# A change to a kernel

A Trainium2 kernel in Tile for eight cores. Each change is traced through the code before it is run; then its result is given, and at the end why.

## The inputs

From the reference program:

~~~python
D_MODEL = 1024
BATCH = 1
SEQ = 1024
DEPTH = 2
CTX_LEN = 256
GRID_W = 64
GMLP_HEADS = 4
GMLP_HEAD_DIM = 64
GMLP_CHUNK = 128
W_A = GMLP_HEADS * GMLP_HEAD_DIM
DIFF_HEADS = 4
DIFF_HEAD_DIM = 64
DIFF_V_DIM = 2 * DIFF_HEAD_DIM
W_B = DIFF_HEADS * DIFF_V_DIM
CONV_GROUPS = 4
CONV_GROUP_DIM = 64
CONV_WIDTH = 3
W_C = CONV_GROUPS * CONV_GROUP_DIM
D_MIX = W_A + W_B + W_C
D_IN = 3 * W_A + 4 * W_B + 4 * W_C
KV_START = 3 * W_A + W_B
KV_END = KV_START + 2 * W_B
Q_BLOCK = 128
ROPE_BASE = 10000.0
ROPE_PAIRS = DIFF_HEAD_DIM // 4
EPS = 1e-6
kernel_name = "hybrid_parallel_heads_dit_trunk"
_drawn_inputs = setup_float32
def setup_float32(seed: int = 0) -> dict:
    key = jax.random.key(0)
    ks = jax.random.split(key, 24)
    f32 = jnp.float32
    nrm = lambda k, shape, s: jax.random.normal(k, shape, f32) * s
    return {
        "x": nrm(ks[0], (BATCH, SEQ, D_MODEL), 1.0),
        "c": nrm(ks[1], (BATCH, D_MODEL), 1.0),
        "ctx": nrm(ks[2], (BATCH, CTX_LEN, D_MODEL), 1.0),
        "c_ctx": nrm(ks[3], (D_MODEL,), 1.0),
        "w_mod": nrm(ks[4], (DEPTH, D_MODEL, 3 * D_MODEL), 0.5 * D_MODEL ** -0.5),
        "b_mod": nrm(ks[5], (DEPTH, 3 * D_MODEL), 0.02),
        "norm_g": 1.0 + nrm(ks[6], (DEPTH, D_MODEL), 0.02),
        "w_in": nrm(ks[7], (DEPTH, D_MODEL, D_IN), D_MODEL ** -0.5),
        "w_out": nrm(ks[8], (DEPTH, D_MIX, D_MODEL), D_MIX ** -0.5),
        "sgu_norm_g": 1.0 + nrm(ks[9], (DEPTH, W_A), 0.02),
        "sgu_w": nrm(ks[10], (DEPTH, GMLP_HEADS, GMLP_CHUNK, GMLP_CHUNK), GMLP_CHUNK ** -0.5),
        "sgu_b": 1.0 + nrm(ks[11], (DEPTH, GMLP_HEADS, GMLP_CHUNK), 0.02),
        "lambda_q1": nrm(ks[12], (DEPTH, DIFF_HEAD_DIM), 0.1),
        "lambda_k1": nrm(ks[13], (DEPTH, DIFF_HEAD_DIM), 0.1),
        "lambda_q2": nrm(ks[14], (DEPTH, DIFF_HEAD_DIM), 0.1),
        "lambda_k2": nrm(ks[15], (DEPTH, DIFF_HEAD_DIM), 0.1),
        "subln_g": 1.0 + nrm(ks[16], (DEPTH, DIFF_V_DIM), 0.02),
        "conv_w": nrm(ks[17], (DEPTH, CONV_WIDTH, W_C), CONV_WIDTH ** -0.5),
        "conv_b": nrm(ks[18], (DEPTH, W_C), 0.02),
        "final_g": 1.0 + nrm(ks[19], (D_MODEL,), 0.02),
    }
def setup_float32(seed=0):
    import zlib
    import numpy as np
    out = dict(_drawn_inputs(seed))
    spreads = {}
    factors = {'ctx': 2.97,
     'norm_g': 6.203,
     'sgu_norm_g': 64.0,
     'sgu_b': 64.0,
     'lambda_q1': 7.455,
     'lambda_k1': 5.764,
     'lambda_q2': 6.372,
     'lambda_k2': 8.0,
     'subln_g': 64.0,
     'conv_b': 63.278,
     'final_g': 8.046}
    for name, (base, spread) in spreads.items():
        noise = np.random.default_rng([zlib.crc32(name.encode()), seed]).standard_normal(out[name].shape)
        drawn = base * np.exp(spread * noise) if base else spread * noise
        out[name] = __import__('jax').numpy.asarray(drawn.astype(out[name].dtype))
    for name, factor in factors.items():
        out[name] = (out[name] * factor).astype(out[name].dtype)
    return out
def setup_inputs():
    return {k: jnp.asarray(v).astype(jnp.bfloat16) for k, v in setup_float32(0).items()}
~~~

## The kernel

This version passes the check below. Parts that the changes do not touch are left out, as marked.

~~~python
import math
import numpy as np
import concourse.bass as bass
import concourse.tile as tile
from concourse import mybir
from concourse.libnrt import PhysicalAddress, get_dma_mask_from_physical, logical_to_physical_core_id
F32 = mybir.dt.float32
BF16 = mybir.dt.bfloat16
ACTF = mybir.ActivationFunctionType
ALU = mybir.AluOpType
AX = mybir.AxisListType
P = 128
NC = 8
D = 1024
KT = 8
TL = 128
TC = 32
T = TL + TC
DEPTH = 2
EPS = 1e-6
WINDOW = 3
WBUFS = 8
ALL8 = ("core_a", "core_b", "hbm")
GROUPS = [list(range(NC))]
COL_Q, COL_K, COL_V = 768, 1280, 1792
COL_U, COL_AV, COL_AZ = 0, 256, 512
COL_BZ, COL_CB, COL_CC, COL_CX, COL_CZ = 2304, 2816, 3072, 3328, 3584
KV_K, KV_V, KV_VC, KV_N = 0, 640, 1152, 1280
def input_shard_spec():
    return {
        "x": (None, ALL8, None),
        "ctx": (None, ALL8, None),
        "w_mod": (None, None, ALL8),
        "b_mod": (None, ALL8),
    }
def _rope_table():
    inv = 10000.0 ** (-np.arange(16, dtype=np.float32) / 16.0)
    tab = np.zeros((NC, P, 2, TL), np.float32)
    tok = np.arange(NC * TL)
    row, col = (tok // 64).astype(np.float32), (tok % 64).astype(np.float32)
    for d in range(P):
        dd = d % 64
        axis, half, pair = dd // 32, (dd % 32) // 16, dd % 16
        ang = ((row if axis == 0 else col) * inv[pair]).astype(np.float32)
        tab[:, d, 0, :] = np.cos(ang).reshape(NC, TL)
        tab[:, d, 1, :] = (np.sin(ang) * (-1.0 if half == 0 else 1.0)).reshape(NC, TL)
    return tab
SHUF = [(i + 16) % 32 for i in range(32)]
def kernel(tc, ins, outs):
    with (
        tc.sbuf_pool(name="const", bufs=1) as cp,
        tc.sbuf_pool(name="wts", bufs=1) as wp,
        tc.sbuf_pool(name="work", bufs=1) as sp,
        tc.psum_pool(name="psS", bufs=2) as psS,
        tc.psum_pool(name="psW", bufs=2) as psW,
        tc.manual_schedule(),
    ):
        _body(tc, ins, outs, cp, wp, sp, psS, psW)
def _sel_table():
    sel = np.zeros((DEPTH * 4, DEPTH, 2, P), np.float32)
    for l in range(DEPTH):
        for ct in range(2):
            for hh in range(2):
                sel[l * 4 + 2 * ct + hh, l, ct, hh * 64 : hh * 64 + 64] = 1.0
    return sel.reshape(DEPTH * 4, DEPTH * 2 * P).astype(mybir.dt.np(BF16))
def _body(tc, ins, outs, cp, wp, sp, psS, psW):
    nc = tc.nc
    pe, dve, act, pool, sync = nc.tensor, nc.vector, nc.scalar, nc.gpsimd, nc.sync
    I32 = mybir.dt.int32
    out = outs[0]
    rope_d = nc.inline_tensor(_rope_table(), name="rope_tab")
    sel_d = nc.inline_tensor(_sel_table(), name="sel_tab")
    halo_d = [nc.dram_tensor(f"halo_d{l}", [NC + 2, 4, 256], F32) for l in range(DEPTH)]
    gate_d = nc.dram_tensor("gate_d", [16, P], F32)
    vnc_d = nc.dram_tensor("vnc_d", [NC * TC, 256], BF16)
    def wbank(dt=F32):
        return psW.tile([P, 512 if dt == F32 else 1024], dt, name="wb", tag="w")
    def stile(name, dt=F32):
        return psS.tile([P, 1536 if dt == F32 else 3072], dt, name=name, tag="S")
    def rsqrt16(eng, y, x):
        shp = list(x.shape)
        n = int(np.prod(shp[1:]))
        t = sp.tile([P, n], F32, name="nwt", tag="nwt%d" % n, bufs=2)
        t = t[0 : shp[0], :]
        eng.tensor_scalar(y.bitcast(I32), x.bitcast(I32), -0.5, float(0x5F3759DF), ALU.mult, ALU.add)
        for c in (3.0, 12.0):
            if n == 1:
                eng.tensor_scalar(t, y, x, y, ALU.mult, ALU.mult)
                eng.tensor_scalar(y, t, -c, y, ALU.add, ALU.mult)
            else:
                eng.tensor_tensor(t, y, y, ALU.mult)
                eng.tensor_tensor(t, t, x, ALU.mult)
                if eng is pool:
                    eng.tensor_scalar(t, t, -c, None, ALU.add)
                    eng.tensor_tensor(y, t, y, ALU.mult)
                else:
                    eng.scalar_tensor_tensor(y, t, -c, y, ALU.add, ALU.mult)
    def rsqrt1(eng, y, x):
        rsqrt16(eng, y, x)
        eng.tensor_scalar(y, y, 1.0 / 16, None, ALU.mult)
# ... lines 101 to 103 left out
    def after(i, j):
        tc.add_manual_dep(
            i.ins, j.ins.name,
            mybir.DependencyInfo(mybir.DependencyClass.Sync, mybir.DependencyReason.DATA),
            reason="weight stream order",
        )
    def wdma(dst, src):
        i = sync.dma_start(out=dst, in_=src)
        w = win[0]
        if len(stream) >= w:
            after(i, stream[-w])
        if gate_on:
            after(i, gate_on.pop())
        stream.append(i)
    def warm(n, w=512):
        pw_ = wbank()
        for _ in range(n):
            pe.matmul(pw_[:, 0:w], ones[:], warmsrc[:, 0:w], start=True, stop=True)
    qz = cp.tile([P, 2, 4, T], BF16, name="qz")
    wt = {}
    def load_w(l, name, c0, n=512, into=None, off=0, mid=None):
        if name == "cz":
            t = wp.tile([P, KT, 256], BF16, name=f"w_{name}{l}", tag="wcz")
        elif into is None:
            t = wp.tile([P, KT, 512], BF16, name=f"w_{name}{l}", tag="wbig", bufs=WBUFS)
# ... lines 129 to 138 left out
    def load_wmod(l):
        t = wp.tile([P, KT, 384], BF16, name=f"wmod{l}", tag="wmod")
        for a in range(2):
            wdma(t[:, 4 * a : 4 * a + 4, :], ins["w_mod"][l, a * 512 : a * 512 + 512, :].rearrange("(k p) c -> p k c", p=P))
        return t
    def load_wout(l):
        t = wp.tile([P, KT, D], BF16, name=f"wout{l}", tag="wout")
        for a in range(4):
            wdma(t[:, 2 * a : 2 * a + 2, :], ins["w_out"][l, a * 256 : a * 256 + 256, :].rearrange("(k p) c -> p k c", p=P))
        wt[(l, "out")] = t
    cvec = cp.tile([16, P], BF16, name="cvec")
    sync.dma_start(out=cvec[0:8, :], in_=ins["c"][:, :].rearrange("o (k p) -> (o k) p", p=P))
    act.dma_start(out=cvec[8:16, :], in_=ins["c_ctx"][:].rearrange("(k p) -> k p", p=P))
    wmod = [load_wmod(0), None]
    xin = sp.tile([P, D], BF16, name="xin")
    act.dma_start(out=xin[:], in_=ins["x"][0])
    cin = sp.tile([TC, D], BF16, name="cin")
    act.dma_start(out=cin[:], in_=ins["ctx"][0])
    vec1 = cp.tile([22, P], BF16, name="vec1")
    identf = cp.tile([P, P], F32, name="identf")
# ... lines 159 to 165 left out
    ident = cp.tile([P, P], BF16, name="ident")
    ones = cp.tile([P, P], BF16, name="ones")
    onesf = cp.tile([P, P], F32, name="onesf")
    epst = cp.tile([P, 1], F32, name="epst")
    junk = cp.tile([P, 1], F32, name="junk")
    zt = cp.tile([4, 256], F32, name="zt")
    lrhs = cp.tile([P, 2, DEPTH], F32, name="lrhs")
    dve.memset(ones[:], 1.0)
    warmsrc = cp.tile([P, 512], BF16, name="warmsrc")
    dve.memset(warmsrc[:], 0.0)
    dve.memset(onesf[:], 1.0)
    dve.memset(epst[:], EPS)
# ... lines 178 to 182 left out
    modrow = [cp.tile([6, P], F32, name=f"modrow{l}") for l in range(DEPTH)]
    modall = [cp.tile([48, P], F32, name=f"modall{l}") for l in range(DEPTH)]
    mc0 = tc.collective(replica_groups=GROUPS, shared_outs=[modall[0][:]], sems=1)
    mcc = mc0.__enter__()
    vec2 = cp.tile([34, P], BF16, name="vec2")
# ... lines 188 to 191 left out
    for i, n in enumerate(["lambda_q1", "lambda_k1", "lambda_q2", "lambda_k2"]):
        pool.dma_start(out=vec2[30 + i : 31 + i, :], in_=ins[n][:, :].rearrange("l d -> (l d)").unsqueeze(0))
    pool.dma_start(out=vec2[0:8, :], in_=ins["final_g"][:].rearrange("(k p) -> k p", p=P))
    pv = wbank(BF16)
    pe.transpose(pv[:, 0:16], cvec[:], ident[0:16, 0:16])
    cs = cp.tile([P, 16], F32, name="cs")
    dve.tensor_copy(cs[:], pv[:, 0:16])
    ce = cp.tile([P, 16], F32, name="ce")
    act.activation(ce[:], cs[:], ACTF.Exp, scale=-1.0)
    dve.tensor_scalar(ce[:], ce[:], 1.0, None, ALU.add)
    dve.reciprocal(ce[:], ce[:])
    silc = cp.tile([P, 2, KT], BF16, name="silc")
    dve.tensor_tensor(silc[:].rearrange("p a k -> p (a k)"), ce[:], cs[:], ALU.mult)
    act.activation(junk[:], epst[:], ACTF.Sqrt)
    V1 = cp.tile([P, 22], F32, name="V1")
    V2 = cp.tile([P, 34], F32, name="V2")
    modT = [cp.tile([P, 24, 2], F32, name=f"modT{l}") for l in range(DEPTH)]
    amul = [cp.tile([P, KT, 2], F32, name=f"amul{l}") for l in range(DEPTH)]
    def mod_mm(l):
        pm = wbank()
        for j in range(3):
            for k in range(KT):
                pe.matmul(
                    pm[:, 2 * j : 2 * j + 2], wmod[l][:, k, j * P : (j + 1) * P], silc[:, :, k],
                    start=(k == 0), stop=(k == KT - 1),
                )
        return pm
    def mod_rows(l, pm):
        mod_c(l, pm)
        return mod_t(l)
    mcs = {}
    def mod_c(l, pm):
        mc = mcs[l] = cp.tile([P, 3, 2], F32, name=f"mc{l}")
        dve.tensor_tensor(
            mc[:], pm[:, 0:6].rearrange("p (j c) -> p j c", c=2),
            V1[:, 16 + 3 * l : 19 + 3 * l].unsqueeze(2).to_broadcast([P, 3, 2]), ALU.add,
        )
    def mod_t(l):
        mc = mcs[l]
        pr = wbank()
        pe.transpose(pr[0:6, 0:P], mc[:].rearrange("p j c -> p (j c)"), identf[:])
        return dve.tensor_copy(modrow[l][:], pr[0:6, 0:P])
    def mod_finish(l):
        pm = wbank()
        pe.transpose(pm[:, 0:48], modall[l][:], identf[0:48, 0:48])
        dve.tensor_copy(modT[l][:].rearrange("p t c -> p (t c)"), pm[:, 0:48])
        dve.scalar_tensor_tensor(
            amul[l][:], modT[l][:, 8:16, :], 1.0, V1[:, l * 8 : l * 8 + 8].unsqueeze(2).to_broadcast([P, KT, 2]),
            ALU.add, ALU.mult,
        )
    xT = sp.tile([P, KT, T], F32, name="xT")
# ... lines 243 to 252 left out
    sq = sp.tile([P, KT, T], BF16, name="sq")
    sd = sp.tile([P, T], F32, name="sd")
    rstd = sp.tile([P, T], F32, name="rstd")
    xr = sp.tile([P, KT, T], F32, name="xr")
# ... lines 257 to 262 left out
    def ssq_to_rstd(n):
        pss = wbank()
        for k in range(KT):
            pe.matmul(pss[:, 0:n], ones[:], sq[:, k, 0:n], start=(k == 0), stop=(k == KT - 1))
        act.activation(sd[:, 0:n], pss[:, 0:n], ACTF.Sqrt, bias=epst[:], scale=1.0 / D)
        dve.reciprocal(rstd[:, 0:n], sd[:, 0:n])
# ... lines 269 to 272 left out
    ssq_to_rstd(T)
    warm(4)
    dve.tensor_tensor(xr[:, :, TL:T], xc_, rstd[:, TL:T].unsqueeze(1).to_broadcast([P, KT, TC]), ALU.mult)
    for k in range(KT):
        dve.tensor_tensor(xr[:, k, 0:TL], xl[:, k, :], rstd[:, 0:TL], ALU.mult)
# ... lines 278 to 280 left out
    hcw = cp.tile([P, 20], F32, name="hcw")
    sub = cp.tile([P, DEPTH], F32, name="sub")
    nlam = cp.tile([P, DEPTH], F32, name="nlam")
    def setup_vectors(pv2):
        dve.tensor_copy(V2[:], pv2[:, 0:34])
        dve.tensor_scalar(hcw[:], V2[:, 8:28], 0.5, None, ALU.mult)
        for l in range(DEPTH):
            dve.tensor_scalar(
# ... lines 289 to 296 left out
    lex = cp.tile([P, 2 * DEPTH], F32, name="lex")
    def setup_lambda_mm():
        pl = wbank()
        pe.matmul(pl[:, 0:4], onesf[:], lrhs[:].rearrange("p a l -> p (a l)"), start=True, stop=True)
        act.activation(lex[:], pl[:, 0:4], ACTF.Exp)
    def setup_lambda():
        dve.tensor_tensor(nlam[:], lex[:, DEPTH : 2 * DEPTH], lex[:, 0:DEPTH], ALU.subtract)
        for l in range(DEPTH):
            dve.tensor_scalar(nlam[:, l : l + 1], nlam[:, l : l + 1], -lam_init[l], None, ALU.add)
    gate_on.append(mrow)
    load_w(0, "v", COL_V)
    ropet = cp.tile([P, 2, TL], F32, name="ropet")
    pid_s = sync.partition_id()
    wdma(ropet[:], rope_d[bass.ds(pid_s, 1)].rearrange("o p a t -> (o p) a t"))
    load_w(0, "q", COL_Q)
    wsr = cp.tile([P, DEPTH * 4, P], BF16, name="wsr")
    wsc = cp.tile([TC, 4, P], BF16, name="wsc")
    poff = (pid_s % 4) * TC
    sgub = cp.tile([8, P], BF16, name="sgub")
    sgubc = cp.tile([4, TC], BF16, name="sgubc")
    selb = cp.tile([8, DEPTH * 2 * P], BF16, name="selb")
    wdma(wsr[:], ins["sgu_w"][:, :, :, :].rearrange("l h p q -> p (l h) q"))
    load_w(0, "uv", COL_U)
    sync.dma_start(out=wsc[:], in_=ins["sgu_w"][0, :, bass.ds(poff, TC), :].rearrange("h p q -> p h q"))
    sync.dma_start(out=sgubc[:], in_=ins["sgu_b"][0, :, bass.ds(poff, TC)])
    load_w(0, "ccx", COL_CC)
    act.dma_start(out=sgub[:], in_=ins["sgu_b"][:, :, :].rearrange("l h p -> (l h) p"))
# ... lines 324 to 329 left out
    def load_rest():
        wmod[1] = load_wmod(1)
        for l in range(DEPTH):
            sync.dma_start(out=halo_d[l][0], in_=zt[:])
            sync.dma_start(out=halo_d[l][NC + 1], in_=zt[:])
    wsT = cp.tile([P, DEPTH * 4, P], BF16, name="wsT")
    wscT = cp.tile([P, 4, TC], BF16, name="wscT")
    bsb = cp.tile([P, DEPTH * 2, P], BF16, name="bsb")
    bsc = cp.tile([P, 2, TC], BF16, name="bsc")
    def setup_sgu(ps):
# ... lines 340 to 346 left out
        for i in range(4):
            pe.matmul(ps[:, i * P : (i + 1) * P], selb[:, i * P : (i + 1) * P], sgub[:], start=True, stop=True)
        for ct in range(2):
            pe.matmul(ps[:, 768 + ct * TC : 768 + (ct + 1) * TC], selb[0:4, ct * P : (ct + 1) * P], sgubc[:], start=True, stop=True)
        return pv2
    def setup_sgu_out(ps):
        pw, pw2 = ps[:, 1024:1536].bitcast(BF16), ps[:, 512:768].bitcast(BF16)
        act.copy(wsT[:].rearrange("p i q -> p (i q)"), pw)
        act.copy(wscT[:].rearrange("p i q -> p (i q)"), pw2[:, 0 : 4 * TC])
        act.mul(bsb[:].rearrange("p i q -> p (i q)"), ps[:, 0:512], 0.5)
        act.mul(bsc[:].rearrange("p i q -> p (i q)"), ps[:, 768 : 768 + 2 * TC], 0.5)
    for l in range(DEPTH):
        upd = l < DEPTH - 1
        TT = T if upd else TL
        h = sp.tile([P, KT, T], BF16, name="h")
# ... lines 362 to 366 left out
        hc = sp.tile([P, KT, TC], F32, name="hc")
        cb_ = lambda ap: ap.to_broadcast([P, KT, TC])
        if l > 0:
            pool.tensor_tensor(hc[:], xT[:, :, TL:T], cb_(amul[l][:, :, 1:2]), ALU.mult)
            pool.tensor_tensor(hc[:], hc[:], cb_(rstd[:, TL:T].unsqueeze(1)), ALU.mult)
        else:
            pool.tensor_tensor(hc[:], xr[:, :, TL:T], cb_(amul[l][:, :, 1:2]), ALU.mult)
        pool.tensor_tensor(h[:, :, TL:T], hc[:], cb_(modT[l][:, 0:8, 1:2]), ALU.add)
        dh = (0, 3, 6) if l > 0 else (4, 5, 6, 7)
        def h_dve(k):
            dve.tensor_scalar(
                h[:, k, 0:TL], xr[:, k, 0:TL], amul[l][:, k, 0:1], modT[l][:, k, 0:1], ALU.mult, ALU.add
            )
        for k in range(KT):
# ... lines 381 to 384 left out
            elif k in dh:
                h_dve(k)
            if k not in dh:
                act.activation(
                    h[:, k, 0:TL], xr[:, k, 0:TL], ACTF.Identity, bias=modT[l][:, k, 0:1], scale=amul[l][:, k, 0:1]
                )
        if l > 0:
            xg = wp.tile([P, 2, D], F32, name="xg", tag="wbig", bufs=WBUFS)
# ... lines 393 to 395 left out
            fg = sp.tile([P, D], BF16, name="fg", tag="sq")
        kkl = sp.tile([P, NC, 640], BF16, name=f"kkg{l}", tag="kkg")
        vvl = sp.tile([P, NC, 640], BF16, name=f"vvg{l}", tag="vvg")
# ... lines 399 to 403 left out
        def proj(dst, w, ntok=T, tok0=0):
            for c in range(w.shape[2] // P):
                for k in range(KT):
                    pe.matmul(
                        dst(c), w[:, k, c * P : (c + 1) * P], h[:, k, tok0 : tok0 + ntok],
                        start=(k == 0), stop=(k == KT - 1),
                    )
        def pair(ps, n):
            return lambda c: ps[:, (c // 2) * 512 + (c % 2) * T : (c // 2) * 512 + (c % 2) * T + n]
        def v3(ps, o):
            return ps[:, o : o + 2 * T].rearrange("p (c t) -> p c t", t=T)
        kks = sp.tile([P, 640], BF16, name="kks")
        kvs = sp.tile([P, 640], BF16, name="kvs")
        def rope(ps, dst, scale, eng):
            ksh = sp.tile([P, 2, TL], F32, name="ksh", bufs=2)
            dve.stream_shuffle(ksh[:], ps[:, :, 0:TL], SHUF)
            t1 = sp.tile([P, 2, TL], F32, name="t1", bufs=2)
            dve.scalar_tensor_tensor(
                t1[:], ps[:, :, 0:TL], scale, ropet[:, 0:1, :].to_broadcast([P, 2, TL]), ALU.mult, ALU.mult
            )
            t2 = sp.tile([P, 2, TL], F32, name="t2", bufs=2)
            dve.scalar_tensor_tensor(
                t2[:], ksh[:], scale, ropet[:, 1:2, :].to_broadcast([P, 2, TL]), ALU.mult, ALU.mult
            )
            if eng is dve:
                eng.tensor_tensor(dst[:, :, 0:TL], t1[:], t2[:], ALU.add)
            else:
                for m in range(2):
                    r_ = slice(m * 64, m * 64 + 64)
                    eng.tensor_tensor(qz[r_, m, dst, 0:TL], t1[r_], t2[r_], ALU.add)
        ks = kks[:].rearrange("p (h t) -> p h t", t=T)
        pk = [wbank(), wbank()]
        dk, wk = lambda c: pk[c // 2][:, (c % 2) * T : (c % 2) * T + T], wt[(l, "k")]
        for k in range(KT):
            for c in range(2):
# ... lines 439 to 451 left out
        def send_k():
            cc.remote_dma_broadcast_einops(kkl[:], kks[:], remote_sem=cc.sems[0], repeat="R p f -> S p R f")
        if not upd:
            send_k()
        pvv = stile("pvv")
        for k in range(KT):
            pe.matmul(pvv[:, 0:512], h[:, k, 0:TL], wt[(l, "v")][:, k, :], start=(k == 0), stop=(k == KT - 1))
        proj(lambda c: pvv[:, 512 + c * TC : 512 + (c + 1) * TC], wt[(l, "v")], TC, TL)
        act.copy(kvs[:, 0:512], pvv[:, 0:512])
        vcopy = act.copy(kvs[:, 512:640], pvv[:, 512:640])
# ... lines 462 to 464 left out
        def send_v():
            cc.remote_dma_broadcast_einops(vvl[:], kvs[:], remote_sem=cc.sems[-1], repeat="R p f -> S p R f")
        if True:
            if not upd:
                send_v()
            pq = [wbank(), wbank()]
            proj(lambda c: pq[c // 2][:, (c % 2) * T : (c % 2) * T + TT], wt[(l, "q")], TT)
            for b in range(2):
                ps = v3(pq[b], 0)
# ... lines 474 to 485 left out
            if upd:
                for k in range(KT):
                    pe.matmul(pu[0:TC, 512:768], h[:, k, TL:T], wt[(l, "uv")][:, k, 256:512], start=(k == 0), stop=(k == KT - 1))
            proj(lambda c: pu[:, 1024 + c * T : 1024 + c * T + TT], wt[(l, "uv")][:, :, 0:256], TT)
            if upd:
                send_k()
            vn = sp.tile([P, 256], BF16, name="vn")
            gss = sp.tile([P, 2], F32, name="gss")
            gsq = sp.tile([P, 256], BF16, name="gsq")
            vnc = sp.tile([TC, 256], BF16, name="vnc")
            gv = sp.tile([P, 2, 256], F32, name="gv")
            rs_ = sp.tile([P, 4], F32, name="rs_")
# ... lines 498 to 502 left out
            for col, (src, np_) in srcs:
                act.activation(gsq[0:np_, :], gv[0:np_, col, :], ACTF.Square, accum_out=gss[0:np_, col : col + 1])
            dve.tensor_scalar(rs_[:, 0:nv], gss[:, 0:nv], 1.0 / 256, EPS, ALU.mult, ALU.add)
            rsqrt16(dve, rs_[:, 2 : 2 + nv], rs_[:, 0:nv])
            def vn_out():
                dve.tensor_scalar(vn[:], gv[:, 0, :], rs_[:, 2:3], 1.0 / 16, ALU.mult, ALU.mult)
# ... lines 509 to 511 left out
            gu = sp.tile([P, 2, T], F32, name="gu")
            act.activation(gu[:, :, 0:TT], v3(pu, 1024)[:, :, 0:TT], ACTF.Gelu_apprx_tanh)
            act.activation(junk[:], epst[:], ACTF.Exp)
            if upd:
                cc.remote_dma_broadcast_einops(vnc_d[:, :], vnc[:], remote_sem=cc.sems[2], repeat="R p f -> S (R p) f")
            tb = sp.tile([P, 2, 164], F32, name="tb")
            for j, w in [(0, 1), (129, 2)] + ([(163, 1)] if upd else []):
                dve.memset(tb[:, :, j : j + w], 0.0)
            pc = stile("pc")
            proj(pair(pc, TT), wt[(l, "ccx")], TT)
            ccs = sp.tile([P, 2, T], F32, name="ccs")
            pcc, pcx = v3(pc, 0), v3(pc, 512)
            act.copy(ccs[:, :, 0:TT], pcc[:, :, 0:TT])
            dve.tensor_tensor(tb[:, :, 1 : 1 + TL], pcx[:, :, 0:TL], ccs[:, :, 0:TL], ALU.mult)
            ed = sp.tile([P, 2, 4], F32, name="ed")
            dve.tensor_copy(ed[:, :, 0:2], tb[:, :, 1:129:127])
            if upd:
                dve.tensor_tensor(tb[:, :, 131 : 131 + TC], pcx[:, :, TL:T], ccs[:, :, TL:T], ALU.mult)
                dve.tensor_copy(ed[:, :, 2:4], tb[:, :, 131:163:31])
            else:
                dve.memset(ed[:, :, 2:4], 0.0)
        def edges():
            pe_ = wbank()
            for c in range(2):
                pe.transpose(pe_[0:4, c * P : (c + 1) * P], ed[:, c, :], identf[:])
            edr = sp.tile([4, 256], F32, name="edr")
            dve.tensor_copy(edr[:], pe_[0:4, 0:256])
            cc.remote_dma_broadcast_einops(
                halo_d[l][1 : NC + 1].rearrange("r e f -> (r e) f"), edr[:], remote_sem=cc.sems[1], repeat="R e f -> S (R e) f"
            )
        hal = sp.tile([P, 2, 4], F32, name="hal")
        def halo_in():
            cc.wait_inc(cc.sems[1], 16, acquire=[halo_d[l][1 : NC + 1]])
            if upd:
                cc.wait_inc(cc.sems[2], 16, acquire=[vnc_d[:, :]])
            coll.__exit__(None, None, None)
            for e, j, s in [(1, 0, 0), (0, 1, 2)] + ([(3, 2, 0), (2, 3, 2)] if upd else []):
                sync.dma_start(
                    out=hal[:, :, j : j + 1],
                    in_=halo_d[l][bass.ds(pid_s + s, 1), e, :].rearrange("o (c p) -> p c o", p=P),
                )
            if upd:
                sync.dma_start(out=vnca[:], in_=vnc_d[bass.ds((pid_s // 4) * P, P), :])
                load_wout(0)
                for nm, c0 in [("k", COL_K), ("v", COL_V), ("q", COL_Q), ("uv", COL_U), ("ccx", COL_CC)]:
# ... lines 557 to 562 left out
        if upd:
            vnca = sp.tile([P, 256], BF16, name="vnca")
            mcoll = []
            def mod_a():
                mod_c(l + 1, mod_mm(l + 1))
            def next_mod():
                mod_t(l + 1)
                c2 = tc.collective(replica_groups=GROUPS, shared_outs=[modall[l + 1][:]], sems=1)
                cc2 = c2.__enter__()
                mcoll.extend([c2, cc2])
                cc2.remote_dma_broadcast_einops(modall[l + 1][:], modrow[l + 1][:], remote_sem=cc2.sems[0], repeat="R c f -> S (R c) f")
            def next_mod3():
                c2, cc2 = mcoll
                cc2.wait_inc(cc2.sems[0], 16, acquire=[modall[l + 1][:]])
                c2.__exit__(None, None, None)
        y = sp.tile([P, 8, T], BF16, name="y")
        uz = sp.tile([P, 2, T], F32, name="uz")
        gc = sp.tile([P, 2, T], F32, name="gc")
        cbz = sp.tile([P, 2, T], F32, name="cbz")
        g2b = sp.tile([P, 4, T], F32, name="g2b")
        def job(nm, g2, b=0):
            w = wt[(l, nm)]
            ps = wbank()
            proj(lambda c: ps[:, c * T : c * T + TT], w[:, :, 256 * b : 256 * b + 256], TT)
            psv = ps[:, 0 : 2 * T].rearrange("p (c t) -> p c t", t=T)[:, :, 0:TT]
            if nm == "cb":
                return lambda: dve.tensor_tensor(g2, psv, gc[:, :, 0:TT], ALU.mult)
            th = sp.tile([P, 2, T], F32, name="th", tag="th", bufs=2)
            act.activation(th[:, :, 0:TT], psv, ACTF.Tanh, scale=0.5)
            return lambda: dve.scalar_tensor_tensor(g2, th[:, :, 0:TT], 1.0, psv, ALU.add, ALU.mult)
        job_b = [lambda b=b: job("bz", g2b[:, 2 * b : 2 * b + 2, 0:TT], b) for b in range(2)]
        mxs = sp.tile([P, 2, T], F32, name="mxs")
        def sgu_mix(tok0, n, v, w, b, wo):
            pmx = wbank()
            for hh in range(4):
                pe.matmul(
                    pmx[(hh % 2) * 64 : (hh % 2) * 64 + 64, (hh // 2) * n : (hh // 2) * n + n],
                    v[:, hh * 64 : hh * 64 + 64], w[:, wo + hh, :], start=True, stop=True,
                )
            def rest():
                for ct in range(2):
                    dve.scalar_tensor_tensor(
                        mxs[:, ct, tok0 : tok0 + n], pmx[:, ct * n : ct * n + n],
                        hcw[:, 16 + l * 2 + ct : 17 + l * 2 + ct], b[:, ct, :], ALU.mult, ALU.add,
                    )
            return rest
        def mix_lat():
            sgu_mix(0, TL, vn, wsT, bsb[:, l * 2 : l * 2 + 2], l * 4)()
        def mix_ctx():
            f = sgu_mix(TL, TC, vnca, wscT, bsc, 0)
            def rest():
                f()
                ya()
            return rest
        def ya():
            pool.tensor_tensor(y[:, 0:2, TL:T], mxs[:, :, TL:T], uz[:, :, TL:T], ALU.mult)
        cva = sp.tile([P, 2, 162], F32, name="cva")
        def conv(w):
            W = 162 if upd else 128
            for ct in range(2):
                wv = hcw[:, (l * 3 + w) * 2 + ct : (l * 3 + w) * 2 + ct + 1]
                c_ = cva[:, ct, 0:W]
                if w == 1:
                    bv = hcw[:, 12 + l * 2 + ct : 13 + l * 2 + ct]
                    dve.tensor_scalar(c_, tb[:, ct, 1 : 1 + W], wv, bv, ALU.mult, ALU.add)
                else:
                    dve.scalar_tensor_tensor(c_, tb[:, ct, w : w + W], wv, c_, ALU.mult, ALU.add)
        idl = sp.tile([P, P], F32, name="idl")
        job_cz = lambda: job("cz", gc[:, :, 0:TT])
        job_cb = lambda: job("cb", cbz[:, :, 0:TT])
        def side_taps():
            W = 162 if upd else 128
            ctm = sp.tile([P, 2, 162], F32, name="ctm")
            w0 = hcw[:, l * 6 : l * 6 + 2].unsqueeze(2).to_broadcast([P, 2, W])
            pool.tensor_tensor(ctm[:, :, 0:W], tb[:, :, 0:W], w0, ALU.mult)
            conv(1)
            conv(2)
            dve.tensor_tensor(uz[:, :, 0:TT], uz[:, :, 0:TT], gu[:, :, 0:TT], ALU.mult)
            pool.tensor_tensor(cva[:, :, 0:W], cva[:, :, 0:W], ctm[:, :, 0:W], ALU.add)
            pool.tensor_tensor(y[:, 0:2, 0:TL], mxs[:, :, 0:TL], uz[:, :, 0:TL], ALU.mult)
        def conv_fix():
            w_ = hcw[:, l * 6 : l * 6 + 6].rearrange("p (w c) -> p c w", c=2)[:, :, 0:3:2]
            cor = sp.tile([P, 2, 4], F32, name="cor")
            for j, a, b in [(0, 0, 128)] + ([(2, 130, 162)] if upd else []):
                pool.tensor_tensor(cor[:, :, j : j + 2], hal[:, :, j : j + 2], w_, ALU.mult)
                e_ = cva[:, :, a : b : b - a - 1]
                pool.tensor_tensor(e_, e_, cor[:, :, j : j + 2], ALU.add)
        def conv_c():
            pool.tensor_tensor(y[:, 6:8, 0:TL], cva[:, :, 0:TL], cbz[:, :, 0:TL], ALU.mult)
            if upd:
                pool.tensor_tensor(y[:, 6:8, TL:T], cva[:, :, 130:162], cbz[:, :, TL:T], ALU.mult)
        def kview(h_, r0, r1, t0, t1):
            return kkl[:, r0:r1, h_ * T + t0 : h_ * T + t1]
        vct = sp.tile([P, 4, NC, TC], BF16, name="vct", tag="cin")
        vcx = sp.tile([P, 2, 512], BF16, name="vcx", tag="xin")
        def v_in():
            cc.wait_inc(cc.sems[-1], 16, acquire=[vvl[:]])
            pool.tensor_copy(vct[:], vvl[:, :, 512:640].rearrange("p r (h t) -> p h r t", t=TC))
        def ctx_values():
            vct2 = vct[:].rearrange("p h r t -> p h (r t)")
            pvx = wbank(BF16)
            for kt in range(2):
                for h_ in range(4):
                    pe.transpose(
                        pvx[:, kt * 512 + h_ * P : kt * 512 + (h_ + 1) * P],
                        vct2[:, h_, kt * P : (kt + 1) * P], ident[:],
                    )
            act.copy(vcx[:].rearrange("p a b -> p (a b)"), pvx[:])
        def vtile(kt, h_):
            if kt < NC:
                return vvl[:, kt, h_ * P : (h_ + 1) * P]
            return vcx[:, kt - NC, h_ * P : (h_ + 1) * P]
        class U:
            pass
        def scores(u, m):
            S = stile("S")
            if u.h == "c":
                for h_ in range(4):
                    pe.matmul(
                        S[h_ * TC : (h_ + 1) * TC, 0:256], qz[:, m, h_, TL:T],
                        kview(h_, 0, 8, TL, T), start=True, stop=True, tile_position=(0, h_ * TC),
                    )
                n = 256
            else:
                lq = qz[:, m, u.h, 0:TL]
                for c in range(2):
                    pe.matmul(S[:, c * 512 : (c + 1) * 512], lq, kview(u.h, 4 * c, 4 * c + 4, 0, TL), start=True, stop=True)
                pe.matmul(S[:, 1024:1280], lq, kview(u.h, 0, 8, TL, T), start=True, stop=True)
                n = 1280
            u.S.append((S, n))
        def rowmax(u, m):
            S, n = u.S[m]
            u.nm = sp.tile([P, 1], F32, name="nm", bufs=4)
            dve.tensor_reduce(u.nm[:], S[:, 0:n], AX.X, ALU.max, negate=True)
        def expo(u, m):
            S, n = u.S[m]
            Pm = sp.tile([P, 1280], BF16, name="Pm", bufs=4)
            act.activation(Pm[:, 0:n], S[:, 0:n], ACTF.Exp, bias=u.nm[:], accum_out=u.sm[:, m : m + 1])
            u.P.append(Pm)
            if m == 0:
                pool.tensor_scalar(es[:, u.i : u.i + 1], u.sm[:, 0:1], u.sm[:, 0:1], EPS, ALU.mult, ALU.mult)
        def norms(u):
            r = sp.tile([P, 1], F32, name="r", bufs=2)
            dve.reciprocal(r[:], u.sm[:, 1:2])
            dg = sp.tile([P, P], BF16, name="dg", bufs=2)
            dve.tensor_scalar(dg[:], idl[:], r[:], u.sm[:, 0:1], ALU.mult, ALU.mult)
            u.dg = [ident, dg]
# ... lines 710 to 719 left out
            def copy():
                if eng is act:
                    act.copy(dst, pa[:, 0 : n * P])
                else:
                    dve.tensor_copy(dst, pa[:, 0 : n * P])
            return copy
        def values(u, S=None):
# ... lines 727 to 737 left out
            def evac():
                osq = sp.tile([P, P], BF16, name="osq", bufs=2)
                act.activation(osq[:], po[:, 0:P], ACTF.Square, accum_out=oss[:, u.i : u.i + 1])
                u.oB = sp.tile([P, P], BF16, name="oB", bufs=5)
                act.copy(u.oB[:], po[:, 0:P])
            return evac
        es = sp.tile([P, 5], F32, name="es", bufs=2)
        oss = sp.tile([P, 5], F32, name="oss", bufs=2)
        osd = sp.tile([P, 5], F32, name="osd", bufs=2)
        orr = sp.tile([P, 5], F32, name="orr", bufs=2)
        def diag(u, eng):
            dgo = sp.tile([P, P], BF16, name="dgo", bufs=4)
            eng.tensor_scalar(dgo[:], ident[:], orr[:, u.i : u.i + 1], None, ALU.mult)
            return dgo
        def srt(u):
            act.activation(osd[:, u.i : u.i + 1], oss[:, u.i : u.i + 1], ACTF.Sqrt, bias=es[:, u.i : u.i + 1], scale=1.0 / P)
        def rcp(u):
            dve.reciprocal(orr[:, u.i : u.i + 1], osd[:, u.i : u.i + 1])
        def finish(us, ds):
            pt = wbank()
            for j, u in enumerate(us):
                pe.matmul(pt[:, j * P : (j + 1) * P], u.oB[:], ds[j][:], start=True, stop=True)
            hs = [u for u in us if u.h != "c"]
            n = len(hs)
            if n:
                h0 = hs[0].h
                dve.scalar_tensor_tensor(
                    y[:, 2 + h0 : 2 + h0 + n, 0:TL], pt[:, 0 : n * P].rearrange("p (a t) -> p a t", t=TL), sub[:, l : l + 1],
                    g2b[:, h0 : h0 + n, 0:TL], ALU.mult, ALU.mult,
                )
            if n < len(us):
                dve.scalar_tensor_tensor(
                    y[:, 2:6, TL:T], pt[:, n * P : (n + 1) * P].rearrange("p (a t) -> p a t", t=TC), sub[:, l : l + 1],
                    g2b[:, :, TL:T], ALU.mult, ALU.mult,
                )
        units = []
        for h_ in ["c", 0, 1, 2, 3] if upd else [0, 1, 2, 3]:
            u = U()
            u.h, u.P, u.dg, u.S, u.i = h_, [], [], [], len(units)
            u.kts = 2 if h_ == "c" else 10
            units.append(u)
        nu = len(units)
        ne = 1
        early = [v for v in units[:ne] if v.h != "c"] + [v for v in units[:ne] if v.h == "c"]
        def early_rstd():
            pool.tensor_scalar(oss[:, 0:ne], oss[:, 0:ne], 1.0 / P, None, ALU.mult)
            pool.tensor_tensor(oss[:, 0:ne], oss[:, 0:ne], es[:, 0:ne], ALU.add)
            rsqrt1(pool, orr[:, 0:ne], oss[:, 0:ne])
            edg.extend(diag(v, pool) for v in early)
        edg = []
        pxs, first = [], set()
        pcol = lambda co: (co // 3) * 512 + (co % 3) * TT
        def oproj(cts, cos=range(8)):
            px = pxs[0]
            if not upd:
                for a in range(2):
                    for ct in cts:
                        pe.matmul(
                            px[:, a * 512 : a * 512 + 512], y[:, ct, 0:TL], wt[(l, "out")][:, ct, a * 512 : a * 512 + 512],
                            start=(a not in first), stop=(ct == 5),
                        )
                        first.add(a)
                return
            for co in cos:
                for ct in cts:
                    pe.matmul(
                        px[:, pcol(co) : pcol(co) + TT], wt[(l, "out")][:, ct, co * P : (co + 1) * P], y[:, ct, 0:TT],
                        start=(co // 3 not in first), stop=(ct == 5 and co in (2, 5, 7)),
                    )
                    first.add(co // 3)
        def oproj_ac():
            pxs.append(stile("px"))
            oproj([6])
        if upd:
            fill = {
                (0, 0): [job_cz],
                (0, 1): [job_cb, job_b[0]],
                (1, 0): [job_b[1]],
                (1, 1): [halo_in, ctx_values, lambda: warm(2)],
                (2, 1): [conv_fix, conv_c],
                (3, 1): [early_rstd, mix_ctx],
                (4, 2): [oproj_ac, lambda: finish(early, edg)],
            }
        else:
            def clear_out():
                for a in range(2):
                    pool.memset(outg[a][:], 0.0)
                finc = tc.collective(replica_groups=GROUPS, shared_outs=[o[:] for o in outg], sems=2)
                fins.extend([finc, finc.__enter__()])
            fins = []
            outg = [wp.tile([P, 4, D], BF16, name=f"outg{a}", tag="wbig", bufs=WBUFS) for a in range(2)]
            fill = {
                (0, 0): [job_cz],
                (0, 1): [job_cb, v_in, ctx_values, clear_out],
                (1, 1): [conv_fix, job_b[0]],
                (2, 1): [conv_c, early_rstd, job_b[1]],
                (3, 0): [],
                (3, 2): [oproj_ac, lambda: finish(early, edg)],
            }
        if not upd:
            pass
        later = []
        prev = pprev = None
        for u in units:
            u.sm = sp.tile([P, 2], F32, name="sm", bufs=3)
            u.aT = sp.tile([P, 10, P], BF16, name="aT", bufs=3)
        u0 = units[0]
        cc.wait_inc(cc.sems[0], 16, acquire=[kkl[:]])
        if not upd:
            scores(u0, 0)
        ja = job("az", uz[:, :, 0:TT])
        if l == 0:
            setup_lambda_mm()
        if upd:
            ja()
            mix_lat()
            edges()
            send_v()
            scores(u0, 0)
            rowmax(u0, 0)
        else:
            rowmax(u0, 0)
            vn_out()
            ja()
            mix_lat()
            edges()
        expo(u0, 0)
        if l == 0:
            setup_lambda()
        pool.tensor_scalar(idl[:], identf[:], nlam[:, l : l + 1], None, ALU.mult)
        def run_fill(key):
            for f in fill.get(key, []):
                r_ = f()
                if callable(r_):
                    later.append(r_)
        for i, u in enumerate(units):
            if i > 0:
                rowmax(u, 0)
                expo(u, 0)
            scores(u, 1)
            run_fill((i, 0))
            if prev:
                norms(prev)
            todo, later = later, []
            if i > 0:
                for f in todo:
                    f()
            rowmax(u, 1)
            if i == 0:
                for f in todo:
                    f()
                side_taps()
                if upd:
                    v_in()
                else:
                    halo_in()
                    sync.dma_start(out=gate_d[:, :], in_=modall[l][32:48, :])
                    sync.dma_start(
                        out=gb, in_=gate_d[:, :].rearrange("(o c) f -> c o f", c=2)[0].partition_broadcast(P)
                    )
                    sync.dma_start(out=fg[:], in_=ins["final_g"][:].partition_broadcast(P))
            if prev:
                turn(prev, 0, act)()
                c1 = turn(prev, 4, dve) if prev.kts > 4 else None
            expo(u, 1)
            if i + 1 < nu:
                scores(units[i + 1], 0)
            if prev and c1:
                c1()
                turn(prev, 8, act if i + 1 < nu else dve)()
            run_fill((i, 2))
            if pprev:
                values(pprev)()
            run_fill((i, 1))
            pprev, prev = prev, u
        u = prev
        act.activation(junk[:], epst[:], ACTF.Sqrt)
        norms(u)
        mid = units[ne : nu - 1]
        for v in mid[:-1]:
            srt(v)
        turn(u, 0, act)()
        c1 = turn(u, 4, dve)
        values(pprev)()
        srt(pprev)
        c1()
        turn(u, 8, dve)()
        oproj([7])
        values(u)()
        srt(u)
        dve.reciprocal(orr[:, ne : nu - 1], osd[:, ne : nu - 1])
        mdg = [diag(v, dve) for v in mid]
        oproj([0])
        if upd:
            mod_a()
        else:
            oproj([2])
        finish(mid, mdg)
        rcp(u)
        udg = diag(u, dve)
        oproj([1])
        if upd:
            oproj([2, 3, 4])
        finish([u], [udg])
        if upd:
# ... lines 943 to 946 left out
        if upd:
            warm(8)
        if upd:
            px = pxs[0]
            for g in range(3):
                c0, n = 3 * g, min(3, 8 - 3 * g)
                if upd:
                    xc = sp.tile([P, 3, TC], F32, name="xc", bufs=2)
                    dve.tensor_tensor(
                        xc[:, 0:n, :], px[:, g * 512 : g * 512 + n * T].rearrange("p (c t) -> p c t", t=T)[:, :, TL:T],
                        modT[l][:, 16 + c0 : 16 + c0 + n, 1:2].to_broadcast([P, n, TC]), ALU.mult,
                    )
                    pool.tensor_tensor(xT[:, c0 : c0 + n, TL:T], xT[:, c0 : c0 + n, TL:T], xc[:, 0:n, :], ALU.add)
                for co in range(c0, c0 + n):
                    dve.scalar_tensor_tensor(
                        xT[:, co, 0:TL], px[:, pcol(co) : pcol(co) + TL], modT[l][:, 16 + co, 0:1], xT[:, co, 0:TL], ALU.mult, ALU.add
                    )
                act.activation(sq[:, c0 : c0 + n, 0:TT], xT[:, c0 : c0 + n, 0:TT], ACTF.Square)
            if upd:
                next_mod3()
# ... lines 967 to 969 left out
    H = D // 2
    xo = sp.tile([P, D], F32, name="xo", tag="xr")
    fss = sp.tile([P, 4], F32, name="fss")
    fsq = sp.tile([P, H], BF16, name="fsq")
    ob = sp.tile([P, D], BF16, name="ob", tag="xin")
    cA, cB = slice(0, H), slice(H, D)
    dve.tensor_tensor(xo[:, cA], px[:, cA], gb[:, cA], ALU.mult)
    pool.tensor_tensor(xo[:, cA], xo[:, cA], xtok[:, cA], ALU.add)
    dve.tensor_tensor(xo[:, cB], px[:, cB], gb[:, cB], ALU.mult)
    dve.tensor_tensor(xo[:, cB], xo[:, cB], xtok[:, cB], ALU.add)
    for a, c_ in enumerate((cA, cB)):
        act.activation(fsq[:], xo[:, c_], ACTF.Square, accum_out=fss[:, a : a + 1])
    for c_ in (cA, cB):
        dve.tensor_tensor(gb[:, c_], xo[:, c_], fg[:, c_], ALU.mult)
    dve.tensor_tensor(fss[:, 2:3], fss[:, 0:1], fss[:, 1:2], ALU.add)
    act.activation(fss[:, 3:4], fss[:, 2:3], ACTF.Sqrt, bias=epst[:], scale=1.0 / D)
    frs = sp.tile([P, 1], F32, name="frs")
# ... lines 987 to 989 left out
    for arm in tc.SwitchCoreId([mybir.EngineType.Pool]):
# ... lines 991 to 994 left out
        fin.remote_dma(
            outg[rank // 4][:, rank % 4, :], ob[:], remote_sem=fin.sems[rank // 4], local_sem=None,
            pid=d_.pnc, routing_id=d_.rid, dma_engine_mask=get_dma_mask_from_physical(arm.pa.phys, dst),
        )
        if rank == 0:
            for a in range(2):
                fin.wait_inc(fin.sems[a], 64 >> a, acquire=[outg[a][:]])
    finc.__exit__(None, None, None)
    for a in range(2):
        sync.dma_start(out=out[0, a * 512 : a * 512 + 512, :].rearrange("(r p) f -> p r f", p=P), in_=outg[a][:])
~~~

## The check

Each version is built for the chip and then run in the instruction-level simulator with its race detector on. The run must end, and the outputs must be finite and agree with the reference within bounds. A version can fail by a data race, a semaphore race, a deadlock, NaN or inf, wrong values, a read of memory that it has not written, or a refusal by the build. The simulator fills memory that was never written with NaN and refuses most reads of bytes that still belong to an earlier tile. Tile gives a tile its slot at its first write; tiles of one tag take their slots in the order in which the code first writes them, while other ready work may be reordered; a deadlock over slots is found when the kernel is built.

## Change 1, to the kernel above

~~~diff
--- before.py
+++ after.py
@@ -617,28 +617,22 @@
         def ya():
             pool.tensor_tensor(y[:, 0:2, TL:T], mxs[:, :, TL:T], uz[:, :, TL:T], ALU.mult)
         cva = sp.tile([P, 2, 162], F32, name="cva")
-        def conv(w):
-            W = 162 if upd else 128
-            for ct in range(2):
-                wv = hcw[:, (l * 3 + w) * 2 + ct : (l * 3 + w) * 2 + ct + 1]
-                c_ = cva[:, ct, 0:W]
-                if w == 1:
-                    bv = hcw[:, 12 + l * 2 + ct : 13 + l * 2 + ct]
-                    dve.tensor_scalar(c_, tb[:, ct, 1 : 1 + W], wv, bv, ALU.mult, ALU.add)
-                else:
-                    dve.scalar_tensor_tensor(c_, tb[:, ct, w : w + W], wv, c_, ALU.mult, ALU.add)
         idl = sp.tile([P, P], F32, name="idl")
         job_cz = lambda: job("cz", gc[:, :, 0:TT])
         job_cb = lambda: job("cb", cbz[:, :, 0:TT])
         def side_taps():
             W = 162 if upd else 128
-            ctm = sp.tile([P, 2, 162], F32, name="ctm")
-            w0 = hcw[:, l * 6 : l * 6 + 2].unsqueeze(2).to_broadcast([P, 2, W])
-            pool.tensor_tensor(ctm[:, :, 0:W], tb[:, :, 0:W], w0, ALU.mult)
-            conv(1)
-            conv(2)
-            dve.tensor_tensor(uz[:, :, 0:TT], uz[:, :, 0:TT], gu[:, :, 0:TT], ALU.mult)
-            pool.tensor_tensor(cva[:, :, 0:W], cva[:, :, 0:W], ctm[:, :, 0:W], ALU.add)
+            c_ = cva[:, :, 0:W]
+            for ct in range(2):
+                wv = hcw[:, (l * 3 + 1) * 2 + ct : (l * 3 + 1) * 2 + ct + 1]
+                bv = hcw[:, 12 + l * 2 + ct : 13 + l * 2 + ct]
+                pool.tensor_scalar(cva[:, ct, 0:W], tb[:, ct, 1 : 1 + W], wv, bv, ALU.mult, ALU.add)
+            for w in (0, 2):
+                wv = hcw[:, (l * 3 + w) * 2 : (l * 3 + w) * 2 + 2].unsqueeze(2).to_broadcast([P, 2, W])
+                ctm = sp.tile([P, 2, 162], F32, name="ctm", bufs=2)
+                pool.tensor_tensor(ctm[:, :, 0:W], tb[:, :, w : w + W], wv, ALU.mult)
+                pool.tensor_tensor(c_, c_, ctm[:, :, 0:W], ALU.add)
+            pool.tensor_tensor(uz[:, :, 0:TT], uz[:, :, 0:TT], gu[:, :, 0:TT], ALU.mult)
             pool.tensor_tensor(y[:, 0:2, 0:TL], mxs[:, :, 0:TL], uz[:, :, 0:TL], ALU.mult)
         def conv_fix():
             w_ = hcw[:, l * 6 : l * 6 + 6].rearrange("p (w c) -> p c w", c=2)[:, :, 0:3:2]
@@ -811,9 +805,9 @@
         if upd:
             fill = {
                 (0, 0): [job_cz],
-                (0, 1): [job_cb, job_b[0]],
-                (1, 0): [job_b[1]],
-                (1, 1): [halo_in, ctx_values, lambda: warm(2)],
+                (1, 0): [job_cb, job_b[0]],
+                (1, 1): [halo_in, ctx_values],
+                (2, 0): [job_b[1]],
                 (2, 1): [conv_fix, conv_c],
                 (3, 1): [early_rstd, mix_ctx],
                 (4, 2): [oproj_ac, lambda: finish(early, edg)],
@@ -821,16 +815,18 @@
         else:
             def clear_out():
                 for a in range(2):
-                    pool.memset(outg[a][:], 0.0)
+                    pool.memset(outg[a][:, 0, 0:1], 0.0)
                 finc = tc.collective(replica_groups=GROUPS, shared_outs=[o[:] for o in outg], sems=2)
                 fins.extend([finc, finc.__enter__()])
             fins = []
             outg = [wp.tile([P, 4, D], BF16, name=f"outg{a}", tag="wbig", bufs=WBUFS) for a in range(2)]
             fill = {
-                (0, 0): [job_cz],
-                (0, 1): [job_cb, v_in, ctx_values, clear_out],
-                (1, 1): [conv_fix, job_b[0]],
-                (2, 1): [conv_c, early_rstd, job_b[1]],
+                (0, 0): [job_cz, job_cb],
+                (0, 1): [clear_out],
+                (1, 0): [job_b[0]],
+                (1, 1): [conv_fix, conv_c, ctx_values],
+                (2, 0): [job_b[1]],
+                (2, 1): [early_rstd],
                 (3, 0): [],
                 (3, 2): [oproj_ac, lambda: finish(early, edg)],
             }
@@ -856,11 +852,11 @@
             scores(u0, 0)
             rowmax(u0, 0)
         else:
+            scores(u0, 1)
             rowmax(u0, 0)
             vn_out()
             ja()
-            mix_lat()
-            edges()
+            v_in()
         expo(u0, 0)
         if l == 0:
             setup_lambda()
@@ -874,18 +870,19 @@
             if i > 0:
                 rowmax(u, 0)
                 expo(u, 0)
-            scores(u, 1)
+            if upd or i > 0:
+                scores(u, 1)
             run_fill((i, 0))
             if prev:
                 norms(prev)
             todo, later = later, []
-            if i > 0:
-                for f in todo:
-                    f()
             rowmax(u, 1)
+            for f in todo:
+                f()
             if i == 0:
-                for f in todo:
-                    f()
+                if not upd:
+                    mix_lat()
+                    edges()
                 side_taps()
                 if upd:
                     v_in()
~~~

### Trace

**Step 1. The hunks in order.**
- Conv hunk: `conv` goes. `side_taps` does all taps on Pool, `ctm` gets `bufs=2`, and the `uz` product moves from VectorE to Pool. Buffers: `cva`, `tb`, `hcw`, `ctm`, `uz`, `gu`.
- `fill` for layer 0: `job_cb` and `job_b[0]` move to (1, 0), `job_b[1]` to (2, 0), and `warm(2)` goes. PSUM tag "w", two banks.
- `clear_out`: the memset of `outg[a][:]` shrinks to `outg[a][:, 0, 0:1]`. Tag "wbig".
- `fill` for layer 1: `job_cb` to (0, 0), `job_b[0]` to (1, 0), `job_b[1]` to (2, 0), `conv_c` and `ctx_values` to (1, 1). `v_in` leaves the table.
- Before the loop, layer 1: `scores(u0, 1)` and `v_in` come early; `mix_lat` and `edges` go. PSUM tag "S", `cc.sems[-1]`.
- In the loop: `scores(u, 1)` is skipped at i = 0 of layer 1, the deferred lambdas always run after `rowmax(u, 1)`, and `mix_lat` and `edges` run there in layer 1.

**Step 2. Are the Pool taps legal and equal?** The new `pool.tensor_scalar(cva..., tb..., wv, bv, ALU.mult, ALU.add)` takes two [P, 1] fp32 pointers, both in SBUF. The form also appears in `rsqrt16` with n == 1, called on Pool by `early_rstd`: `eng.tensor_scalar(t, y, x, y, ALU.mult, ALU.mult)`. No operand is in PSUM, which the Trainium skill's PSUM page closes to GpSimd.

Columns: l = 0, w = 1 reads hcw 2 and 3, as `conv(1)` did. w = 0 reads 0:2 and w = 2 reads 4:6; for l = 1 the ranges are 6:8 and 10:12. The sum is the same up to rounding.

Is `tb` fully written? For l = 0, W = 162, the widest read is 2:164. The data occupy 1..128 and 131..162; the memsets cover 0, 129..130 and 163. For l = 1, W = 128, the widest read is 2:130, and 129 is zeroed. That closes.

**Step 3. `ctm` and `uz`.** The two trips w = 0 and w = 2 take two `ctm` slots; the next layer reuses them after their Pool readers. Growth is 1296 bytes of data per partition, before padding; the total cannot be formed with lines left out, so no sum is made. `uz` is written by `ja()` before the loop in both layers, `gu` earlier still. Tile's tracking orders the VectorE write before the Pool read, and `y[:, 0:2]` follows from `mxs`.

**Step 4. "w" banks, layer 0.** i = 0: `job_cz` holds one bank until its lambda in `todo`. i = 1: `job_cb` and `job_b[0]` hold both banks. Does anything ask for a third before they are read? Between them stand `norms(prev)` and `rowmax(u, 1)`, which take no "w" tile; then both lambdas run, and `turn` follows. i = 2 has one bank in use. At i = 4 `mix_ctx`'s bank from (3, 1) is read after `rowmax(u, 1)`; no `wbank()` stands between in the printed lines. No slot cycle.

**Step 5. "w" banks, layer 1.** i = 0: `job_cz` and `job_cb` hold both. `rowmax(u, 1)` needs only the earlier score matmuls, then the cz lambda writes `gc`, then the cb lambda reads `gc`. Only then do `mix_lat` and `edges` take banks. `th` has two slots: az, cz, bz 0, bz 1, each read before the second next is written.

**Step 6. "S" slots, layer 1.** From pvv on, the order is pvv, pu, pc, S(u0,0), S(u0,1). The fourth needs pu's readers, the fifth pc's: `act.copy(ccs...)` and the `tb` product, both earlier in the text. pu's left-out readers (498 to 502) cannot be seen. `u.S` gets m = 0 then m = 1, and the skip at i = 0 prevents a third entry. `scores(units[1], 0)` comes after `expo(u0, 0)`. `kkl` is acquired before both calls. Closed on the printed lines.

**Step 7. Waits.** `v_in` waits for `cc.sems[-1]` at 16 once per layer. In layer 1 `send_v` stands before the q projection, so no core needs a later instruction of another to meet it. `edges` precedes `halo_in`, and `coll.__exit__` now comes after the `v_in` wait. `ctx_values` at (1, 1) follows `v_in`, and `values(u0)` at i = 2 reads `vcx` later. `conv_fix` and `conv_c` at (1, 1) find `hal` and `cbz` set at i = 0. `mix_lat` finds `vn` from `vn_out()`, and `side_taps` finds `mxs`.

**Step 8. Who writes the rest of `outg`?** Each tile is [P, 4, D] bf16, 4096 elements per partition. The old memset wrote all of them; the new one writes element 0 of row 0. The other writer is the tail's remote DMA:

`for arm in tc.SwitchCoreId(...)`: `fin.remote_dma(outg[rank // 4][:, rank % 4, :], ob[:], ..., pid=d_.pnc, ...)`.

One arm sends one [P, D] row to one destination, with no inner loop at that indentation. Rank 0 fills `outg[0][:, 0, :]`, rank 3 `outg[0][:, 3, :]`, rank 7 `outg[1][:, 3, :]`. Eight sends fill exactly one core's two tiles; filling eight cores would take 64. Lines 991 to 994, which set `rank` and `dst`, are left out, but the waits show which core receives: `if rank == 0: ... fin.wait_inc(fin.sems[a], 64 >> a, acquire=[outg[a][:]])`. Only rank 0 waits. The count 64 >> a is the passing code's own and is unchanged.

**Step 9. Who reads it?** After the switch, outside any arm: `for a in range(2): sync.dma_start(out=out[0, a * 512 : ...], in_=outg[a][:])`. Every core runs this and reads all 4096 elements per partition. On core 0 the eight rows arrived. On cores 1 to 7 no remote DMA fills them, and the memset now leaves 4095 of 4096 elements unwritten. The slots of "wbig" held weight tiles, so the bytes still belong to those, or were never written. Formerly the full memset covered exactly these reads. Could `shared_outs` count as a write? No printed line makes it write bytes.

**Step 10. Slot release for the small memset.** It remains the first write and so takes the slot; in layer 1 the bz weights are read no later than before. No new ordering fault there.

**Step 11. Forecast.** The schedule, bank and conv changes close on printed lines. The shrunken memset leaves the final output DMA on seven cores reading bytes that `outg` never received, on every schedule. The expected first failure is that refused read. The doubt lies in the left-out destination lines and in whether claiming the tile by its first write is enough for the simulator.

Verdict before the run: it reads memory that it has not written, or goes out of bounds (chance of passing: 24 in 100).

### Result

The version read memory that it had not written, or went out of bounds.

~~~text
concourse.bass_interp.WorkerFailure: Worker process crashed during simulation: 3 (exit code 1), 4 (exit code 1), 8 (exit code 1)
Worker 3 raised RuntimeError: Attempt to read data for sbuf tensor outg0_1635 (id: 232) accessed memory that's potentially conflicting with
- w_k1_840 (line 128, id: 136)
(The other workers' errors are in this exception's `raised`, and on stderr.)
~~~

## Trying a fix

Steps 8, 9 and 11 found this fault: worker 3's outg0_1635 is `outg[0]`, whose unwritten bytes still belong to w_k1_840 in a "wbig" slot. The line `pool.memset(outg[a][:, 0, 0:1], 0.0)` set it off. A repair must write all of both tiles before the output DMA.

~~~diff
--- before.py
+++ after.py
@@ -816,5 +816,5 @@
             def clear_out():
                 for a in range(2):
-                    pool.memset(outg[a][:, 0, 0:1], 0.0)
+                    pool.memset(outg[a][:], 0.0)
                 finc = tc.collective(replica_groups=GROUPS, shared_outs=[o[:] for o in outg], sems=2)
                 fins.extend([finc, finc.__enter__()])
~~~

The full memset covers both outg tiles on every core before `shared_outs` announces them, so the closing DMA reads zeros or received rows. It takes no further slot and no space. The risk is a second fault in the moved jobs, the early `v_in` or the two ctm slots, which the crash may have hidden. The printed lines show none, so passing is likely. Chance of passing: 88 in 100.

The patched version passed the check.

The run confirms that a full memset of `outg` on every core closes the fault, and that the rest of the change passes with it; the patched version was not run on a chip. The patch cures the fault and gives up one part of the change, the small memset. "A repair must write all of both tiles" is too strong: the closing DMA could instead be limited to the receiving core, if the other copies of `out` are not needed.

## Why change 1 failed

The deciding rule is the stated check: most reads of bytes still belonging to an earlier tile are refused, this output DMA's among them. The wait does not help a core that receives nothing: `fin.wait_inc` only declares a count, and the join pads the other cores up to it. Before the change, `pool.memset(outg[a][:], 0.0)` wrote every byte that the closing DMA reads.

On a chip (not run) the non-receiving cores would send stale weights to their `out`. Whether anyone uses those copies is not printed, so harm is unclear.

The trace in hindsight. Steps 8 and 9 decided it, and they hold in their conclusion. One sentence of step 8, "Only rank 0 waits", is not exact: only rank 0 announces arrivals, while the read after the join waits on every core for a count that the join pads where nothing arrives. Step 8 inferred the receiver, because the lines that set `rank` and `dst` are left out; step 6 left some of pu's readers unseen, and the patched version passed with them as they are. The result settles the second doubt in the last step and the question in step 9: claiming the tile by a one-element write does not make the rest readable, and neither does `shared_outs`. The message lists three workers rather than seven; it does not say how the others would have ended.

To carry over. When a clearing write of a reused tile is shrunk, list every later read on every core, receivers and non-receivers alike, and check that some write on that same core, or a row that arrives there, covers each byte read.
